# A change to a kernel

A Trainium2 kernel in Tile. Each change is traced through the code before it is run; then its result is given, and at the end why.

## The inputs

From the reference program:

~~~python
D_MODEL = 2048
BATCH = 1
SEQ = 256
DEPTH = 1
HEAD_DIM = 128
A_Q_HEADS = 8
A_KV_HEADS = 2
A_GROUP = A_Q_HEADS // A_KV_HEADS
A_HALF_WINDOW = 128
A_BLOCK = 128
B_PATTERNS = ((128, 1), (512, 4), (2048, 16))
B_N_GROUPS = len(B_PATTERNS)
B_HEADS_PER_GROUP = 4
B_HEADS = B_N_GROUPS * B_HEADS_PER_GROUP
B_BLOCK = 64
N_BUCKETS = 32
MAX_DISTANCE = 1024
N_BIAS_HEADS = A_Q_HEADS + B_HEADS
A_Q_W = A_Q_HEADS * HEAD_DIM
A_KV_W = A_KV_HEADS * HEAD_DIM
B_W = B_HEADS * HEAD_DIM
B_OUT_W = B_HEADS_PER_GROUP * HEAD_DIM
IN_PROJ_W = A_Q_W + 2 * A_KV_W + 3 * B_W + 2 * D_MODEL
D_FF = 11 * D_MODEL // 4
CONV_WIDTH = 3
PLE_DIM = 256
RMS_EPS = 1e-6
NEG_INF = -1e30
kernel_name = "hybrid_gated_window_dilated_encoder"
_drawn_inputs = setup_inputs
def setup_inputs(seed: int = 0) -> dict:
    key = jax.random.key(seed)
    ks = jax.random.split(key, 20)
    f32 = jnp.float32
    def nrm(k, shape, scale):
        return jax.random.normal(k, shape, f32) * scale
    def gain(k, shape):
        return 1.0 + 0.05 * jax.random.normal(k, shape, f32)
    return {
        "x": nrm(ks[0], (BATCH, SEQ, D_MODEL), 1.0),
        "p": nrm(ks[1], (DEPTH, BATCH, SEQ, PLE_DIM), 1.0),
        "rel_bias_table": nrm(ks[2], (N_BUCKETS, N_BIAS_HEADS), 0.5),
        "attn_norm": gain(ks[3], (DEPTH, D_MODEL)),
        "w_in": nrm(ks[4], (DEPTH, D_MODEL, IN_PROJ_W), D_MODEL ** -0.5),
        "sink_a": nrm(ks[5], (DEPTH, A_Q_HEADS), 0.5),
        "w_branch_a": nrm(ks[6], (DEPTH, A_Q_W, D_MODEL), A_Q_W ** -0.5),
        "w_branch_b": nrm(ks[7], (DEPTH, B_OUT_W, D_MODEL), B_OUT_W ** -0.5),
        "w_out": nrm(ks[8], (DEPTH, D_MODEL, D_MODEL), D_MODEL ** -0.5),
        "ffn_norm": gain(ks[9], (DEPTH, D_MODEL)),
        "w_ffn_gate": nrm(ks[10], (DEPTH, D_MODEL, D_FF), D_MODEL ** -0.5),
        "w_ffn_up": nrm(ks[11], (DEPTH, D_MODEL, D_FF), D_MODEL ** -0.5),
        "conv_w": nrm(ks[12], (DEPTH, CONV_WIDTH, D_FF), CONV_WIDTH ** -0.5),
        "conv_b": nrm(ks[13], (DEPTH, D_FF), 0.02),
        "w_ffn_down": nrm(ks[14], (DEPTH, D_FF, D_MODEL), D_FF ** -0.5),
        "ple_norm": gain(ks[15], (DEPTH, D_MODEL)),
        "w_ple_gate": nrm(ks[16], (DEPTH, D_MODEL, D_MODEL), D_MODEL ** -0.5),
        "w_ple_proj": nrm(ks[17], (DEPTH, PLE_DIM, D_MODEL), PLE_DIM ** -0.5),
        "final_norm": gain(ks[18], (D_MODEL,)),
    }
def setup_inputs(seed=0):
    import zlib
    import numpy as np
    out = dict(_drawn_inputs(seed))
    spreads = {}
    factors = {'attn_norm': 6.223, 'sink_a': 8.0, 'conv_b': 25.226, 'ple_norm': 54.928, 'ffn_norm': 6.725}
    for name, (base, spread) in spreads.items():
        noise = np.random.default_rng([zlib.crc32(name.encode()), seed]).standard_normal(out[name].shape)
        drawn = base * np.exp(spread * noise) if base else spread * noise
        out[name] = __import__('jax').numpy.asarray(drawn.astype(out[name].dtype))
    for name, factor in factors.items():
        out[name] = (out[name] * factor).astype(out[name].dtype)
    return out
~~~

## The kernel

This version passes the check below. Parts that the changes do not touch are left out, as marked.

~~~python
import math
from contextlib import ExitStack
import numpy as np
import concourse.bass as bass
import concourse.tile as tile
from concourse import mybir
from concourse._compat import with_exitstack
F32 = mybir.dt.float32
FR = mybir.dt.float32r
AF = mybir.ActivationFunctionType
ALU = mybir.AluOpType
AX = mybir.AxisListType
P = 128
T = 256
D = 2048
KC = D // P
HD = 128
QH, KVH = 8, 2
GRP = QH // KVH
HALF_A = 128
PATTERNS = ((128, 1), (512, 4), (2048, 16))
NG, HG = 3, 4
BH = NG * HG
NH = QH + BH
NBUCK = 32
# ... lines 26 to 32 stand in the diff
PIECE = 16
SUB = 8
AW = 3 * P
BW = T + 1
HALVES = [slice(t * P, (t + 1) * P) for t in range(2)]
TWINS = [slice(t, T, 2) for t in range(2)]
GELU_C = math.sqrt(2.0 / math.pi)
QA, KA, VA = 0, 8, 10
QB, KB, VB = 12, 24, 36
GA, GB = 48, 64
def _bucket(rel):
    half = NBUCK // 2
    exact = half // 2
    n = np.abs(rel)
    side = np.where(rel > 0, half, 0)
    nf = np.maximum(n, 1).astype(np.float64)
    large = exact + (np.log(nf / exact) / math.log(MAXD / exact) * (half - exact)).astype(np.int64)
    return side + np.where(n < exact, n, np.minimum(large, half - 1))
def _plan():
    def project(kind, i, n):
        jobs.append((kind, i, n))
    jobs = []
    for g in range(KVH):
        project("k", g, KA + g)
    for h in range(FIRST - KVH):
        project("q", h, QA + h)
    jobs.append(("v", (0, 1), (VA, VA + 1)))
    for h in range(FIRST - KVH, QH):
        project("q", h, QA + h)
    for j in range(HG):
        if j % 2 == 0:
            jobs.append(("v", (KVH + j, KVH + j + 1), (VB + j, VB + j + 1)))
        for g in range(NG):
            project("k", KVH + g * HG + j, KB + g * HG + j)
        far = [g * HG + j for g in range(1, NG)]
        jobs.append(("v", tuple(KVH + i for i in far), tuple(VB + i for i in far)))
        for g in range(NG):
            project("q", QH + g * HG + j, QB + g * HG + j)
    return jobs
# ... lines 72 to 92 stand in the diff
        stages[stage] = range(len(pieces), len(pieces) + len(items) // PIECE)
        for i in range(0, len(items), PIECE):
            pieces.append(("f", items[i:i + PIECE]))
    def quads(stage, n0, n1, pattern, k0=0):
        stages[stage] = range(len(pieces), len(pieces) + len(pattern))
        for i, c in enumerate(pattern):
            a, b = k0 + 2 * i, k0 + 2 * i + 1
            pieces.append((c, [(n0, a), (n1, a), (n1, b), (n0, b)]))
    def wide(stage, n, chunks):
        stages[stage] = range(len(pieces), len(pieces) + chunks // 4)
        for k in range(0, chunks, 4):
            pieces.append(("w", [(n, k + i) for i in range(4)]))
    a = [("w_in", k, j[2]) for k in range(KC) for j in _JOBS[:FIRST]]
    for _, _, n in _JOBS[FIRST:]:
# ... lines 107 to 127 stand in the diff
        pieces.append(("s", [(n0, 0), (n1, 0), (n1, 1), (n0, 1)]))
    quads("G0", ("w_ple_gate", 0), ("w_ple_gate", WIDE), ALT)
    for s in (2, 3):
        wide("G%d" % s, ("w_ple_gate", s * WIDE), KC)
    return pieces, stages
_PIECES, _STAGES = _pieces()
_NPIECES = len(_PIECES)
def _unit_list():
    units, of = [], []
    for p, (kind, _) in enumerate(_PIECES):
        if p == 0:
            cuts = [("n", a * P, b * P) for a, b in ((0, 3), (3, 7), (7, 11), (11, PIECE))]
# ... lines 140 to 146 stand in the diff
_UNITS, _UNITS_OF = _unit_list()
_FBLOCKS = [(u, o) for p, (kind, _) in enumerate(_PIECES) if kind == "f" for u in _UNITS_OF[p]
            for o in range((_UNITS[u][3] - _UNITS[u][2]) // P)]
# ... lines 150 to 155 stand in the diff
    const = ctx.enter_context(tc.tile_pool(name="const", bufs=1))
    wpool = ctx.enter_context(tc.tile_pool(name="wpool", bufs=1))
    big = ctx.enter_context(tc.tile_pool(name="big", bufs=1))
    dram = ctx.enter_context(tc.tile_pool(name="dram", bufs=1, space=bass.MemoryType.DRAM))
    ps = ctx.enter_context(tc.tile_pool(name="ps", bufs=1, space=bass.MemoryType.PSUM))
    sc = ctx.enter_context(tc.tile_pool(name="sc", bufs=2))
    BANK = {"M2": 0, "M3": 1, "M4": 2, "M1": 3, "M7": 4, "M5": 5, "M6": 6, "P22": 7}
    RING = {"acc": (0, 1, 2), "sp": (3, 4), "pt": (5, 6), "misc": (7,), "e": (0, 1, 2, 3, 5, 6, 4)}
    turns = {"acc": 1}
    def bank(which, *shape):
        if which in RING:
            n = turns.get(which, 0)
            turns[which] = n + 1
            which = RING[which][n % len(RING[which])]
        else:
            which = BANK[which]
        return ps.tile(list(shape) or [P, 2 * T], F32, name="bank", tag="b%d" % which, bufs=1)
    x = big.tile([P, KC, T], F32, name="x", tag="R1")
    cl = const.tile([P, 4 * KC + 4 * FC + QH], F32, name="cl")
    nc.scalar.dma_start(x[:, 0:1, :], xt[:, 0:1, :])
    nc.scalar.dma_start(cl[:, :KC], cols[:, :KC])
    ident = const.tile([P, P], F32, name="ident")
    ones = const.tile([P, P], F32, name="ones")
    nc.vector.memset(ones, 1.0)
# ... lines 180 to 182 left out
    nc.scalar.activation(warm, mhalf, AF.Tanh)
    idle = bank("misc", P, P)
    for _ in range(WARM):
        nc.tensor.matmul(idle, ones, ones, start=True, stop=True)
    def gain(i, n):
        return cl[:, i * KC + n:i * KC + n + 1]
    def tap(i, f):
        return cl[:, 4 * KC + i * FC + f:4 * KC + i * FC + f + 1]
    sinks = cl[:, 4 * KC + 4 * FC:]
    raws, made = {}, {}
    state = {"raw": 0, "unit": 0, "at": 0, "early": True,
             "u": RINGS["u"], "v": RINGS["v"]}
    def load(r, a=0, b=PIECE):
        if a == 0:
            raws[r] = wpool.tile([P, PIECE * P], F32, name="raw", bufs=3)
        nc.sync.dma_start(raws[r][:, a * P:b * P], wts[r][:, a * P:b * P])
        state["raw"] = r + 1
    def produce():
        u = state["unit"]
        p, kind, a, b = _UNITS[u]
# ... lines 203 to 209 stand in the diff
            nc.vector.tensor_tensor(q[2], q[2], q[0], op=ALU.subtract)
            nc.vector.tensor_tensor(q[3], q[3], q[2], op=ALU.subtract)
        src = raw[:, a:b]
        pool = wpool if ring == "u" else held["tok"]
# ... lines 214 to 227 stand in the diff
        while state["unit"] <= u:
            produce()
# ... lines 230 to 236 stand in the diff
        hi, lo = weights(u)
        w = slice(o * P, (o + 1) * P)
        nc.tensor.matmul(acc, hi[:, w], m, start=first, stop=False, skip_group_check=True)
        nc.tensor.matmul(acc[:, T:], lo[:, w], m[:, :T], start=False, stop=last, skip_group_check=True)
        state["at"] += 1
        if o == _LAST_OF[u]:
            drop(u)
    def product(i, moving, n, ring):
        acc = bank(ring)
        for k in range(n):
            run_due(i, k)
            block(acc, moving(k), k == 0, k == n - 1)
        return acc
    def value_product(i, paired):
        accs = [bank("acc") for _ in range(2)]
        for k in range(KC):
            run_due(i, k)
            u, o = _FBLOCKS[state["at"]]
            hi, lo = (w[:, o * P:(o + 2) * P] for w in weights(u))
            for t, acc in enumerate(accs):
                tokens = (TWINS if paired else HALVES)[t]
                xh, xl = (hs[:, k, c:c + T][:, tokens] for c in (0, T))
                nc.tensor.matmul(acc[:, :T], xh, hi, start=(k == 0), stop=False)
                nc.tensor.matmul(acc[:, :T], xh, lo, start=False, stop=False)
                nc.tensor.matmul(acc[:, :T], xl, hi, start=False, stop=(k == KC - 1))
            state["at"] += 2
            if o + 1 == _LAST_OF[u]:
                drop(u)
        return accs
    def thirds(acc, stationary, w, first, last):
        (sh, sl), (wh, wl) = stationary, w
        nc.tensor.matmul(acc, sh, wh, start=first, stop=False)
        nc.tensor.matmul(acc, sh, wl, start=False, stop=False)
        nc.tensor.matmul(acc, sl, wh, start=False, stop=last)
    def part(m, t):
        return [m[:, c + t * P:c + (t + 1) * P] for c in (0, T)]
    def quad_stage(stage, moving, combos=None, tags=("M2", "M3", "M4", "P22")):
        pieces = list(_STAGES[stage])
        accs, left = {}, {}
        held["accs"] = accs
        def acc(name):
            if name not in accs:
                accs[name] = bank(name)
                return accs[name], True
# ... lines 281 to 287 stand in the diff
            left[name] -= 1
            thirds(a, stationary, w, first, left[name] == 0)
        def cut(u, i):
            return [w[:, i * WIDE:(i + 1) * WIDE] for w in weights(u)]
        for i, p in enumerate(pieces):
# ... lines 293 to 299 stand in the diff
                    w = cut(us[c], n if c == 0 else 1 - n)
                    put(tags[2 * t + n], part((a, b)[c], t), w)
                drop(us[0])
                drop(us[1])
# ... lines 304 to 312 stand in the diff
                    if gone is not None:
                        drop(us[gone])
        return accs
    def wide_stage(stage, moving, names, joint=1):
        pieces = list(_STAGES[stage])
        accs = [bank(name) for name in names]
        alone = len(pieces) - joint
        for i, span in [(i, 1) for i in range(alone)] + [(alone, joint)]:
            g = 0
            for t in range(2):
                for c in range(4 * span):
                    run_due(stage, i, g)
                    g += 1
                    u = _UNITS_OF[pieces[i + c // 4]][c % 4 // 2]
                    w = [h[:, c % 2 * WIDE:(c % 2 + 1) * WIDE] for h in weights(u)]
                    k = 4 * i + c
                    thirds(accs[t], part(moving(k), t), w, k == 0, k == 4 * len(pieces) - 1)
                    if t and c % 2:
                        drop(u)
# ... lines 332 to 341 stand in the diff
            nc.vector.scalar_tensor_tensor(u, acc[:, :T], scale, t, op0=ALU.mult, op1=ALU.add)
        return u
    def halves(dst, src):
        nc.scalar.activation(dst[:, :T], src, AF.Copy)
        nc.vector.tensor_tensor(dst[:, T:], src, dst[:, :T].bitcast(F32), op=ALU.subtract)
    def gained(dst, src, g):
        nc.scalar.activation(dst[:, :T], src, AF.Copy, scale=g)
        nc.vector.scalar_tensor_tensor(dst[:, T:], src, g, dst[:, :T].bitcast(F32),
                                       op0=ALU.mult, op1=ALU.subtract)
# ... lines 351 to 357 stand in the diff
        nc.vector.tensor_scalar(v, s, 1.0 / D, EPS, op0=ALU.mult, op1=ALU.add)
        r = sc.tile([P, n], F32, name="rr", bufs=4)
# ... lines 360 to 373 stand in the diff
            rc[key] = root(sums(total, columns), len(columns))
            dg = diagonal(rc[key])
            at(i[1], spread, key, dg)
        at(i[0], ask)
    due, rt, rc, held = {}, {}, {}, {}
    def at(i, f, *a):
        due.setdefault(i, []).append((f, a))
    def run_due(*i):
        for f, a in due.pop(i, []):
            f(*a)
        if i[0] == "B0" and i[1] < 4:
            for k in range(2):
                run_due(NA + i[1], 2 * i[2] + k)
    att = ExitStack()
    ap_ = att.enter_context(tc.tile_pool(name="att", bufs=2))
    ya = big.tile([P, QH, 2 * T], FR, name="ya")
    yb = big.tile([P, HG, 2 * T], FR, name="yb")
    hs = big.tile([P, KC, 2 * T], FR, name="hs", tag="R0")
    tot = ap_.tile([P, T], F32, name="tot", bufs=1)
    oh = ap_.tile([NBUCK, 2 * T], F32, name="oh", tag="near", bufs=1)
    tb = sc.tile([NBUCK, NH], F32, name="tb", bufs=1)
    mk = ap_.tile([NH, 2 * T], F32, name="mk", tag="s1", bufs=2)
# ... lines 396 to 420 left out
    ready = done = 0
    for step in order:
        if len(step) == 3:
            produce()
        else:
            for k in range(*step):
                gained(hs[:, k, :], x[:, k, :], gain(0, k))
            ready = step[1]
# ... lines 429 to 442 left out
    rows = ap_.tile([NH, 2 * T], F32, name="rows", tag="s1", bufs=2)
    keep(nc.vector.tensor_tensor(rows, b, mk, op=ALU.add))
# ... lines 445 to 449 left out
    def bias(h0, n):
# ... lines 451 to 454 left out
        nc.sync.dma_start(dst, bass.AP(tensor=hold.tensor, offset=hold.offset + h0 * 2 * T,
                                       ap=lines + [[2 * T, n], [1, dst.shape[-1]]]))
    def view(a, offset, *dims):
        return bass.AP(tensor=a.tensor, offset=a.offset + offset, ap=[a.ap[0], *([step, n] for step, n in dims)])
    def paired(a, back=False):
        return view(a, T - 1, (-1, P), (-P, 2)) if back else view(a, 0, (1, P), (P, 2))
    def pairs(a):
        return view(a, 0, (2, P), (1, 2))
    qs, ks, vs = {}, {}, {}
    def thrice(out, stationary, moving, first=True, last=True):
# ... lines 465 to 522 left out
    def values(w, heads, y):
# ... lines 524 to 527 left out
        for g, (_, k) in enumerate(heads[1:]):
# ... lines 529 to 531 left out
        row = ya[:, y] if y < QH else yb[:, y - QH]
        hi, lo = row[:, :T], row[:, T:]
        if len(heads) == 1:
            ov = o[:, ::-1]
        else:
            ov, hi, lo = paired(o, True), pairs(hi), pairs(lo)
        nc.scalar.activation(hi, ov, AF.Copy)
        nc.vector.tensor_tensor(lo, ov, hi.bitcast(F32), op=ALU.subtract)
# ... lines 540 to 547 left out
    def after(job, i, acc, u=None):
        kind, n = job[0], job[1]
# ... lines 550 to 598 left out
    for i, job in enumerate(_JOBS):
        kind, n = job[:2]
        if i < FIRST:
            firsts[i] = gather(firsts[i], SCALE if kind == "q" else 1.0,
                               ap_.tile([P, T], F32, name="first", tag="k", bufs=7), keep)
            continue
        if i == FIRST:
            rms([(START, 6), (START, 12)], tot, 0, HALVES + TWINS)
            for c, (h0, h) in enumerate([(0, 4), (4, 4), (8, 4), (12, 4), (16, 4)]):
                at(((FIRST, 8), (START + 1, 8), (START + 3, 8), (START + 5, 8), (START + 7, 8))[c], bias, h0, h)
        if kind == "v":
            acc = value_product(i, n[0] >= KVH + HG)
        else:
            acc = product(i, lambda k: hs[:, k, :], KC, "acc")
        if i == FIRST:
            for e in range(FIRST):
                late = max(e - KVH, 0)
                at((START + late, 5 if late else 13), after, _JOBS[e], START, None, firsts[e])
            at((START, 13), after, job, START, acc)
        else:
            after(job, i, acc)
    held["out"] = "M1"
    cut = [slice(n * WIDE, (n + 1) * WIDE) for n in range(4)]
    def open_tok():
        att.close()
        held["tok"] = ctx.enter_context(tc.tile_pool(name="tok", bufs=1))
# ... lines 625 to 641 stand in the diff
            finish(t, n, held["accs"][names[2 * t + n]])
        at((stage, last, 0), first)
# ... lines 644 to 657 stand in the diff
        nc.vector.tensor_tensor(f[:, 1], f[:, 0], x11, op=ALU.subtract)
        nc.vector.tensor_tensor(f[:, 3], x12, f[:, 1], op=ALU.subtract)
        s = tok.tile([P, 2, 4, P], FR, name="S", tag="S%d" % tag)
        nc.scalar.activation(s[:, 0], f, AF.Copy)
        nc.vector.tensor_tensor(s[:, 1], f, s[:, 0].bitcast(F32), op=ALU.subtract)
# ... lines 663 to 669 stand in the diff
    def turn_back(which, pair, dst, src, scale):
        p = bank(which, P, 2, T)
        for k in range(2):
            for t in range(2):
                nc.tensor.transpose(p[:, k, t * P:(t + 1) * P], src(t)[:, k * P:(k + 1) * P], ident)
        if scale is None:
            d = dst[:, 2 * pair:2 * pair + 2]
            nc.scalar.activation(d[:, :, :T], p, AF.Copy, scale=0.5)
            nc.vector.scalar_tensor_tensor(d[:, :, T:], p, 0.5, d[:, :, :T].bitcast(F32),
                                           op0=ALU.mult, op1=ALU.subtract)
        else:
            for k in range(2):
                gained(dst[:, 2 * pair + k, :], p[:, k], gain(scale, 2 * pair + k))
    def merged_pair(which, pair, c):
        turn_back(which, pair, held["merged"], lambda t: c[t][:, pair % 2 * T:(pair % 2 + 1) * T], None)
    def merged_turns(stage, j, c):
        for i, when in enumerate(((stage, 0, 3), (stage, 1, 1))):
            at(when, merged_pair, "P22", 2 * j + i, c)
    def halved(r):
# ... lines 689 to 711 stand in the diff
        for half, (stage, y, names) in enumerate((("ba%d" % j, ya, ("M1", "M6")), ("bb%d" % j, yb, ("M7", "M5")))):
            accs = wide_stage(stage, lambda k: y[:, k, :], names)
            for t in range(2):
                m = c[t][:, cut[half]]
                nc.vector.scalar_tensor_tensor(m, m, 1.0, accs[t], op0=ALU.add, op1=ALU.mult)
                if half:
                    nc.vector.tensor_tensor(c[t][:, cut[0]], c[t][:, cut[0]], m, op=ALU.add)
        merged_turns("B%d" % (j + 1) if j < 3 else "D0", j, c)
    xr = big.tile([P, 2, D], F32, name="xr", tag="ya")
    def load_rows(n):
        nc.sync.dma_start(xr[:, :, cut[n]], xrow[:, :, cut[n]])
    def residual(stage, s, moving, key, square):
        wide = slice(2 * s * WIDE, 2 * (s + 1) * WIDE)
        def ready():
            for t in range(2):
                nc.vector.tensor_tensor(xr[:, t, wide], xr[:, t, wide], held["c"][t], op=ALU.add)
        def finish(t, n, a):
            r = xr[:, t, cut[2 * s + n]]
            nc.vector.tensor_tensor(r, r, a, op=ALU.add)
# ... lines 731 to 737 stand in the diff
        q = sc.tile([P, 2], F32, name="rs")
        nc.vector.tensor_tensor(q, held["ssq"][:, 0], held["ssq"][:, 1], op=ALU.add)
        return root(q, 2)
    for n in range(4):
        at(("D0", n + 1, 0), load_rows, n)
    at(("D0", 2, 4), combine, "merged", held["merged"], 6, 2)
    held["ssq"] = sc.tile([P, 2, 2], F32, name="ssq")
    residual("D0", 0, lambda k: held["merged"][:, k, :], "merged", True)
# ... lines 746 to 820 stand in the diff
    gains = last[:, 2 * D:]
    nc.sync.dma_start(gains, gainrow)
    for pair, which in enumerate(("M2", "M3", "M4", "P22")):
        at(("pp0", 0, 4 + pair), rows_pair, which, 4 + pair, pl, 2)
# ... lines 825 to 840 stand in the diff
        for e in range(4):
            at(("pp%d" % s, 0, 2 * e + 2), lambda e: project(e // 2, e % 2, held["accs"][names[e]]), e)
        quad_stage("pp%d" % s, Rows, tags=names)
        run_due("pp%d" % s, 0, 8)
    ssq = sc.tile([P, 2, 4], F32, name="ssq3", bufs=1)
    def ple(t, n, a, c):
        r = xr[:, t, cut[n]]
        nc.scalar.activation(c, a, AF.Tanh, scale=held["rp"][:, t:t + 1])
        nc.vector.scalar_tensor_tensor(c, c, 1.0, ph[:, t, cut[n]], op0=ALU.add, op1=ALU.mult)
        nc.vector.tensor_tensor(r, r, c, op=ALU.add)
        nc.scalar.activation(c, r, AF.Square, accum_out=ssq[:, t, n:n + 1])
        nc.vector.tensor_tensor(r, r, gains[:, cut[n]], op=ALU.mult)
    def first_rows(t, n, a):
        c = held["c"][t][:, cut[n]]
        nc.vector.tensor_tensor(c, a, c, op=ALU.add)
        ple(t, n, c, c)
    quads("G0", lambda k: pl[:, k, :], lambda i: combos["pl", i], first_rows)
    c = outputs()
    for a, t in zip(wide_stage("G2", lambda k: pl[:, k, :], ("M1", "M7")), range(2)):
        ple(t, 2, a, c[t][:, cut[0]])
    accs = wide_stage("G3", lambda k: pl[:, k, :], ("M5", "M6"), 2)
    known = sc.tile([P, 2], F32, name="known", bufs=1)
    nc.vector.tensor_reduce(known, ssq[:, :, :3], axis=AX.X, op=ALU.add)
    nc.vector.tensor_scalar(known, known, D * EPS, None, op0=ALU.add)
    for t in range(2):
        ple(t, 3, accs[t], c[t][:, cut[1]])
        v = sc.tile([P, 1], F32, name="v3")
        nc.vector.tensor_scalar(v, ssq[:, t, 3:], known[:, t:t + 1], 1.0 / D, op0=ALU.add, op1=ALU.mult)
        r = sc.tile([P, 1], F32, name="r3")
        nc.gpsimd.tensor_tensor(r, v, mhalf[:, :1], op=ALU.pow)
        for n in range(4):
            row = xr[:, t, cut[n]]
# ... lines 873 to 878 left out
def _layout(inputs):
# ... lines 880 to 882 left out
    wts = np.empty((_NPIECES, P, PIECE * P), f)
    for i, (kind, items) in enumerate(_PIECES):
# ... lines 885 to 888 left out
        wts[i] = np.concatenate(cols, axis=1)
# ... lines 890 to 892 left out
    pt = np.asarray(inputs["p"])[0, 0].T.reshape(2, P, T).transpose(1, 0, 2)
# ... lines 894 to 911 left out
def kernel(**inputs):
# ... lines 913 to 916 left out
    for name, a in _layout(inputs).items():
        a = np.ascontiguousarray(a)
        arrays[f"in_{name}"] = a
        args.append(nc.dram_tensor(f"in_{name}", a.shape, mybir.dt.from_np(a.dtype), kind="ExternalInput").ap())
    args.append(nc.dram_tensor("out_0", (P, 2, D), F32, kind="ExternalOutput").ap())
# ... lines 922 to 926 left out
~~~

## The check

Each version is built for the chip and then run in the instruction-level simulator with its race detector on. The run must end, and the outputs must be finite and agree with the reference within bounds. A version can fail by a data race, a semaphore race, a deadlock, NaN or inf, wrong values, a read of memory that it has not written, or a refusal by the build. The simulator fills memory that was never written with NaN and refuses most reads of bytes that still belong to an earlier tile. Tile gives a tile its slot at its first write; tiles of one tag take their slots in the order in which the code first writes them, while other ready work may be reordered; a deadlock over slots is found when the kernel is built.

## Change 1, to the kernel above

~~~diff
--- before.py
+++ after.py
@@ -26,7 +26,6 @@
 MAXD = 1024
 FF = 11 * D // 4
 FC = FF // P
-FHALF = FC // 2
 EPS = 1e-6
 NEG = -1e30
 SCALE = HD ** -0.5
@@ -72,21 +71,15 @@
 FIRST = 7
 START = FIRST + 1
 WARM = 9
-JOINT = 4
 WIDE = 2 * T
 _JOBS = _plan()
 NA = len(_JOBS)
 ALT = "SsSsSsSs"
-DOWN = "SsSsSsSsSss"
-STANDARD = "s" * 8
-def _ffn(half):
-    jobs = []
-    for f in range(FHALF + 1):
-        if f < FHALF:
-            jobs.append(("g", half * FHALF + f))
-        if f:
-            jobs.append(("u", half * FHALF + f - 1))
-    return jobs
+FIRST_GATES = "ssssSsSs"
+OUTPUT = "SdSdSdSd"
+MLP = "SSdsdSds"
+DOWN = ("SSsSsSsSssss", "SSsSsSsSss")
+MLP_GROUPS = (range(0, 6), range(6, 11))
 def _pieces():
     pieces, stages = [], {}
     def blocks(stage, items):
@@ -107,21 +100,17 @@
         a += [("w_in", k, c) for k in range(KC) for c in (n if isinstance(n, tuple) else (n,))]
     blocks("A", a)
     for j in range(4):
-        quads("B%d" % j, ("w_in", GA * P + j * WIDE), ("w_in", GB * P + j * WIDE), ALT if j else STANDARD)
+        quads("B%d" % j, ("w_in", GA * P + j * WIDE), ("w_in", GB * P + j * WIDE), ALT if j else FIRST_GATES)
         wide("ba%d" % j, ("w_branch_a", j * WIDE), QH)
         wide("bb%d" % j, ("w_branch_b", j * WIDE), HG)
     for s in range(2):
-        quads("D%d" % s, ("w_out", 2 * s * WIDE), ("w_out", (2 * s + 1) * WIDE), ALT)
-    for half in range(2):
-        names = {"g": "w_ffn_gate", "u": "w_ffn_up"}
-        jobs = [(names[kind], f) for kind, f in _ffn(half)]
-        joint = 0 if half else JOINT
-        e = [(name, k, f) for k in range(KC) for name, f in jobs[:joint]]
-        e += [(name, k, f) for name, f in jobs[joint:] for k in range(KC)]
-        blocks("E%d" % half, e)
+        quads("D%d" % s, ("w_out", 2 * s * WIDE), ("w_out", (2 * s + 1) * WIDE), OUTPUT)
+    for half, groups in enumerate(MLP_GROUPS):
+        for g in groups:
+            quads("E%d" % g, ("w_ffn_gate", g * WIDE), ("w_ffn_up", g * WIDE), MLP)
         for s in range(2):
             quads("F%d%d" % (half, s), ("w_ffn_down", 2 * s * WIDE), ("w_ffn_down", (2 * s + 1) * WIDE),
-                  DOWN, half * FHALF)
+                  DOWN[half], 4 * groups[0])
     for s in range(2):
         stages["pp%d" % s] = [len(pieces)]
         n0, n1 = ("w_ple_proj", 2 * s * WIDE), ("w_ple_proj", (2 * s + 1) * WIDE)
@@ -140,7 +129,7 @@
         elif kind == "S":
             cuts = [("n", 0, WIDE), ("n", 2 * WIDE, 4 * WIDE), ("T13", 0, 2 * WIDE), ("T24", 2 * WIDE, 4 * WIDE)]
         else:
-            cuts = [("n", 0, 2 * WIDE), ("n", 2 * WIDE, 4 * WIDE)]
+            cuts = [("n", 0, 2 * WIDE), ("d" if kind == "d" else "n", 2 * WIDE, 4 * WIDE)]
         of.append(list(range(len(units), len(units) + len(cuts))))
         units += [(p, *cut) for cut in cuts]
     return units, of
@@ -150,6 +139,7 @@
 _LAST_OF = {u: o for u, o in _FBLOCKS}
 _EARLY = [0] + list(np.cumsum([_LAST_OF[u] + 1 for u in range(40)]))
 RINGS = {"u": 6, "v": 2}
+HELD_TAGS = ({"act": (1, 2, 0, 3, 4), "next": (1, 2, 0)}, {"act": (3, 4, 0, 1, 2), "next": (3, 4, 0, 1)})
 @with_exitstack
 def _encoder(ctx: ExitStack, tc, xt, pt, xrow, cols, gainrow, table, onehot, mask, ident_in, wts, out):
     nc = tc.nc
@@ -203,7 +193,7 @@
         while state["raw"] < min(p + 3, _NPIECES):
             load(state["raw"])
         raw = raws[p]
-        ring = "u" if kind == "n" else "v"
+        ring = "u" if kind in "nd" else "v"
         if kind == "T13":
             q = [raw[:, i * WIDE:(i + 1) * WIDE] for i in range(4)]
             nc.vector.tensor_tensor(raw[:, :2 * WIDE], raw[:, WIDE:3 * WIDE], raw[:, :2 * WIDE], op=ALU.subtract)
@@ -214,14 +204,19 @@
         hi = pool.tile([P, b - a], FR, name=ring + "h", bufs=RINGS[ring])
         lo = pool.tile([P, b - a], FR, name=ring + "l", bufs=RINGS[ring])
         nc.scalar.activation(hi, src, AF.Copy)
-        nc.vector.tensor_tensor(lo, src, hi.bitcast(F32), op=ALU.subtract)
+        if kind == "d":
+            nc.scalar.activation(lo, src, AF.Copy, scale=-1.0)
+            nc.gpsimd.dma_start(lo, wts[p][:, a:b], accum_op=ALU.add)
+        else:
+            nc.vector.tensor_tensor(lo, src, hi.bitcast(F32), op=ALU.subtract)
         made[u] = (hi, lo)
         state["unit"] = u + 1
         state[ring] -= 1
     def pump():
         while not state["early"] and state["unit"] < len(_UNITS):
             p, kind = _UNITS[state["unit"]][:2]
-            if state["u" if kind == "n" else "v"] <= 0 or kind != "n" and "tok" not in held:
+            ring = "u" if kind in "nd" else "v"
+            if state[ring] <= 0 or ring == "v" and "tok" not in held:
                 break
             produce()
     def weights(u):
@@ -230,7 +225,7 @@
         return made[u]
     def drop(u):
         del made[u]
-        state["u" if _UNITS[u][1] == "n" else "v"] += 1
+        state["u" if _UNITS[u][1] in "nd" else "v"] += 1
         pump()
     def block(acc, m, first, last):
         u, o = _FBLOCKS[state["at"]]
@@ -281,7 +276,7 @@
             return accs[name], False
         for p in pieces:
             kind = _PIECES[p][0]
-            for name in (list(tags) * 2 if kind == "s" else ["M1", "M7", "M5", "M6", "M2", "M3", "M4"]):
+            for name in (list(tags) * 2 if kind in "sd" else ["M1", "M7", "M5", "M6", "M2", "M3", "M4"]):
                 left[name] = left.get(name, 0) + 1
         def put(name, stationary, w):
             a, first = acc(name)
@@ -293,7 +288,7 @@
             kind = _PIECES[p][0]
             us = _UNITS_OF[p]
             a, b = moving(2 * i), moving(2 * i + 1)
-            if kind == "s":
+            if kind in "sd":
                 for g in range(8):
                     run_due(stage, i, g)
                     t, n, c = g // 4, g // 2 % 2, g % 2
@@ -304,9 +299,10 @@
             else:
                 s = combos(i)
                 sums = [(s[:, 0, e], s[:, 1, e]) for e in range(4)]
+                plain = [("M2", part(b, 0), 1, 1, None), ("M3", sums[3], 1, 0, 1)]
+                mixed = [("M7", sums[2], 2, 1, None), ("M5", sums[0], 2, 0, 2), ("M6", sums[1], 3, 0, None)]
                 for g, (name, stationary, u, c, gone) in enumerate((
-                        ("M1", part(a, 0), 0, 0, 0), ("M7", sums[2], 2, 1, None), ("M5", sums[0], 2, 0, 2),
-                        ("M6", sums[1], 3, 0, None), ("M2", part(b, 0), 1, 1, None), ("M3", sums[3], 1, 0, 1),
+                        ("M1", part(a, 0), 0, 0, 0), *(plain + mixed if i else mixed + plain),
                         ("M4", part(b, 1), 3, 1, 3))):
                     run_due(stage, i, g)
                     put(name, stationary, cut(us[u], c))
@@ -332,10 +328,10 @@
         return accs
     keep = tc.keep_in_program_order
     def gather(acc, scale=1.0, u=None, keep=lambda ins: ins):
-        t = sc.tile([P, T], F32, name="t")
+        t = ap_.tile([P, T], F32, name="t")
         keep(nc.scalar.activation(t, acc[:, T:], AF.Copy, scale=scale))
         if u is None:
-            u = sc.tile([P, T], F32, name="u")
+            u = ap_.tile([P, T], F32, name="u")
         if scale == 1.0:
             nc.vector.tensor_tensor(u, acc[:, :T], t, op=ALU.add)
         else:
@@ -351,7 +347,7 @@
     def sums(total, columns):
         s = bank("misc", P, len(columns))
         for c, tokens in enumerate(columns):
-            nc.tensor.matmul(s[:, c:c + 1], total[:, tokens], ones[:, :1], start=True, stop=True)
+            keep(nc.tensor.matmul(s[:, c:c + 1], total[:, tokens], ones[:, :1], start=True, stop=True))
         return s
     def root(s, n):
         v = sc.tile([P, n], F32, name="rv")
@@ -360,14 +356,14 @@
         nc.gpsimd.tensor_tensor(r, v, mhalf[:, :n], op=ALU.pow)
         return r
     def diagonal(r):
-        dg = sc.tile([P, T], F32, name="rdg", bufs=1)
+        dg = ap_.tile([P, T], F32, name="rdg", bufs=1)
         for t in range(2):
             nc.vector.tensor_scalar(dg[:, t * P:(t + 1) * P], ident, r[:, t:t + 1], None, op0=ALU.mult)
         return dg
     def spread(key, dg):
         b = bank("misc", P, T)
         nc.tensor.matmul(b, ones, dg, start=True, stop=True)
-        rt[key] = sc.tile([P, T], F32, name="rms", bufs=1)
+        rt[key] = ap_.tile([P, T], F32, name="rms", bufs=1)
         nc.scalar.activation(rt[key], b, AF.Copy)
     def rms(i, total, key, columns=HALVES):
         def ask():
@@ -625,17 +621,16 @@
     def outputs():
         held["c"] = [held["tok"].tile([P, 2 * WIDE], F32, name="c", tag="c%d" % (t + 1)) for t in range(2)]
         return held["c"]
-    def row_sums(stage, last, finish, strassen=True, ready=None):
+    def row_sums(stage, last, finish, ready=None):
         names = ("M2", "M3", "M4", "P22")
         def first():
             c = outputs()
-            if strassen:
-                a = held["accs"]
-                nc.scalar.activation(c[0][:, cut[0]], a["M1"], AF.Copy)
-                nc.vector.tensor_tensor(c[0][:, cut[1]], a["M6"], c[0][:, cut[0]], op=ALU.add)
-                nc.vector.tensor_tensor(c[1][:, cut[0]], a["M7"], c[0][:, cut[1]], op=ALU.add)
-                nc.vector.tensor_tensor(c[0][:, cut[1]], a["M5"], c[0][:, cut[1]], op=ALU.add)
-                nc.vector.tensor_tensor(c[1][:, cut[1]], a["M5"], c[1][:, cut[0]], op=ALU.add)
+            a = held["accs"]
+            nc.scalar.activation(c[0][:, cut[0]], a["M1"], AF.Copy)
+            nc.vector.tensor_tensor(c[0][:, cut[1]], a["M6"], c[0][:, cut[0]], op=ALU.add)
+            nc.vector.tensor_tensor(c[1][:, cut[0]], a["M7"], c[0][:, cut[1]], op=ALU.add)
+            nc.vector.tensor_tensor(c[0][:, cut[1]], a["M5"], c[0][:, cut[1]], op=ALU.add)
+            nc.vector.tensor_tensor(c[1][:, cut[1]], a["M5"], c[1][:, cut[0]], op=ALU.add)
             if ready:
                 ready()
         def end(t, n):
@@ -644,14 +639,14 @@
         for t in range(2):
             for n in range(2):
                 at((stage, last, 2 * (2 * t + n + 1)), end, t, n)
-    def quads(stage, moving, combos, finish, strassen=True, ready=None):
+    def quads(stage, moving, combos, finish, ready=None):
         last = len(_STAGES[stage]) - 1
-        row_sums(stage, last, finish, strassen, ready)
+        row_sums(stage, last, finish, ready)
         quad_stage(stage, moving, combos)
         run_due(stage, last, 8)
     def sums_of(u, tag):
         tok = held["tok"]
-        f = tok.tile([P, 4, P], F32, name="cmb")
+        f = tok.tile([P, 4, P], F32, name="cmb", tag="cc")
         x11, x21, x12, x22 = (u[:, k, t * P:(t + 1) * P] for k in range(2) for t in range(2))
         nc.vector.tensor_tensor(f[:, 0], x21, x22, op=ALU.add)
         nc.vector.tensor_tensor(f[:, 2], x11, x21, op=ALU.subtract)
@@ -663,7 +658,7 @@
         return s
     combos = {}
     def combine(key, m, pair, tag):
-        u = held["tok"].tile([P, 2, T], F32, name="pair", bufs=2)
+        u = held["tok"].tile([P, 2, T], F32, name="ut")
         both = m[:, 2 * pair:2 * pair + 2].bitcast(F32)
         nc.vector.tensor_tensor(u, both[:, :, :T], both[:, :, T:], op=ALU.add)
         combos[key, pair] = sums_of(u, tag)
@@ -689,23 +684,22 @@
         h = sc.tile([P, 2], F32, name="rh")
         nc.vector.tensor_scalar(h, r[:, :2], 0.5, None, op0=ALU.mult)
         return h
-    at(("B0", 4, 0), open_tok)
-    for i in range(0, 8, 2):
-        at(("B0", 4 + i // 2, 4), combine, "hs", hs, i, i // 2)
+    at(("B0", 3, 0), open_tok)
+    for i, when in ((4, (3, 1)), (6, (3, 6)), (0, (5, 2)), (2, (7, 2))):
+        at(("B0", *when), combine, "hs", hs, i, i // 2)
     rh = halved(rc[0])
     for j in range(4):
         def gated(t, n, a):
             c = held["c"][t][:, cut[n]]
-            if j:
-                nc.vector.tensor_tensor(c, a, c, op=ALU.add)
-                a = c
+            nc.vector.tensor_tensor(c, a, c, op=ALU.add)
+            a = c
             nc.scalar.activation(c, a, AF.Tanh, scale=rh[:, t:t + 1])
         if j == 1:
             at(("ba1", 0, 0), combine, "merged", held["merged"], 0, 4)
         if j == 3:
             at(("B3", 2, 4), combine, "merged", held["merged"], 2, 0)
             at(("B3", 4, 4), combine, "merged", held["merged"], 4, 1)
-        quads("B%d" % j, lambda k: hs[:, k, :], lambda i: combos["hs", i], gated, j > 0)
+        quads("B%d" % j, lambda k: hs[:, k, :], lambda i: combos["hs", i], gated)
         if j == 0:
             held["merged"] = big.tile([P, KC, 2 * T], FR, name="merged", tag="R1")
         c = held["c"]
@@ -731,7 +725,7 @@
             if n and square:
                 nc.scalar.activation(held["c"][t], xr[:, t, wide], AF.Square,
                                      accum_out=held["ssq"][:, s, t:t + 1])
-        quads(stage, moving, lambda i: combos[key, i], finish, True, ready)
+        quads(stage, moving, lambda i: combos[key, i], finish, ready)
     def rows_pair(which, pair, dst, scale):
         turn_back(which, pair, dst, lambda t: xr[:, t, pair * T:(pair + 1) * T], scale)
     def rows_root():
@@ -746,75 +740,111 @@
     hf = big.tile([P, KC, 2 * T], FR, name="hf", tag="R0")
     for pair, when in enumerate((("D1", 0, 2), ("D1", 0, 5), ("D1", 1, 0), ("D1", 1, 3))):
         at(when, rows_pair, "P22", pair, hf, 1)
+    at(("D1", 1, 2), combine, "hf", hf, 0, 3)
+    at(("D1", 2, 4), combine, "hf", hf, 1, 4)
     residual("D1", 1, lambda k: held["merged"][:, k, :], "merged", True)
-    for pair, which in enumerate(("M2", "M3", "M4", "P22")):
-        at(("E0", 2 + pair), rows_pair, which, 4 + pair, hf, 1)
-    def norm_columns():
-        at(("E0", 11), spread, 1, diagonal(rows_root()))
-    at(("E0", 8), norm_columns)
+    def rows_scale():
+        held["r1"] = rows_root()
+        held["r1"] = (held["r1"], halved(held["r1"]))
+    def rows_combine(stage, pairs, tags, when):
+        for pair, tag, i in zip(pairs, tags, when):
+            at((stage, *i), combine, "hf", hf, pair, tag)
+    mlp_pairs = [i for i, c in enumerate(MLP) if c == "S"]
+    for pair, when in enumerate((("E0", 0, 2), ("E0", 0, 5), ("E0", 1, 0), ("E0", 1, 3))):
+        at(when, rows_pair, "P22", 4 + pair, hf, 1)
+    at(("E0", 4, 0), rows_scale)
+    at(("E0", 2, 4), combine, "hf", hf, 5, 0)
     def activation_row(k):
-        k %= FHALF
-        tile, k = (held["act"][0], k) if k < 16 else (held["act"][1], k - 16) if k < 20 else (held["act"][2], k - 20)
-        return tile[:, k, :]
-    def mlp(kind, n, acc):
-        tok = held["tok"]
-        if kind == "g":
-            if n % 2 == 0:
-                held["gw"] = tok.tile([P, 4, T], F32, name="gw", tag="c%d" % (n // 2 % 2 + 1))
-            c, w = (held["gw"][:, 2 * (n % 2) + i] for i in range(2))
-            u = gather(acc)
-            nc.vector.tensor_tensor(u, u, rt[1], op=ALU.mult)
-            nc.vector.tensor_scalar(c, u, tap(1, n), tap(3, n), op0=ALU.mult, op1=ALU.add)
-            nc.vector.scalar_tensor_tensor(c[:, 1:], u[:, :-1], tap(0, n), c[:, 1:], op0=ALU.mult, op1=ALU.add)
-            nc.vector.scalar_tensor_tensor(c[:, :-1], u[:, 1:], tap(2, n), c[:, :-1], op0=ALU.mult, op1=ALU.add)
-            nc.scalar.activation(w, c, AF.Square)
-            nc.vector.tensor_scalar(w, w, 0.044715, 1.0, op0=ALU.mult, op1=ALU.add)
-            nc.vector.tensor_tensor(w, w, c, op=ALU.mult)
-            nc.scalar.activation(w, w, AF.Tanh, scale=GELU_C)
-            nc.vector.scalar_tensor_tensor(c, w, 1.0, c, op0=ALU.add, op1=ALU.mult)
-            held["gelu", n] = c
-        else:
-            if n % 2 == 0:
-                held["pair"] = tok.tile([P, 2, T], F32, name="pair", bufs=2)
-            u = gather(acc, u=held["pair"][:, n % 2])
-            nc.vector.scalar_tensor_tensor(u, u, 0.5, rt[1], op0=ALU.mult, op1=ALU.mult)
-            nc.vector.tensor_tensor(u, u, held.pop(("gelu", n)), op=ALU.mult)
-            halves(activation_row(n), u)
-            pair = n % FHALF // 2
-            if n % 2 and DOWN[pair] == "S":
-                combos["act", pair] = sums_of(held["pair"], pair // 2)
-    for half in range(2):
+        i = k // 16 if k < 20 else 2
+        return held["act"][i][:, k - (0, 16, 20)[i], :]
+    def turned(n, pair, c):
+        p = bank("P22", P, 2, T)
+        for k in range(2):
+            for t in range(2):
+                at_ = n * WIDE + pair * T + k * P
+                nc.tensor.transpose(p[:, k, t * P:(t + 1) * P], c[t][:, at_:at_ + P], ident)
+        u = held["tok"].tile([P, 2, T], F32, name="ut" if n else "gt", bufs=1 if n else 2)
+        nc.scalar.activation(u, p, AF.Copy)
+        return u
+    def mixer(f, g):
+        c = held["tok"].tile([P, 2, T], F32, name="cc")
+        for k in range(2):
+            nc.scalar.activation(c[:, k], g[:, k], AF.Identity, scale=tap(1, f + k), bias=tap(3, f + k))
+            nc.vector.scalar_tensor_tensor(c[:, k, 1:], g[:, k, :-1], tap(0, f + k), c[:, k, 1:],
+                                           op0=ALU.mult, op1=ALU.add)
+            nc.vector.scalar_tensor_tensor(c[:, k, :-1], g[:, k, 1:], tap(2, f + k), c[:, k, :-1],
+                                           op0=ALU.mult, op1=ALU.add)
+        nc.scalar.activation(g, c, AF.Square, scale=math.sqrt(0.044715))
+        nc.vector.scalar_tensor_tensor(g, g, 1.0, c, op0=ALU.add, op1=ALU.mult)
+        nc.scalar.activation(g, g, AF.Tanh, scale=GELU_C)
+        nc.vector.scalar_tensor_tensor(c, g, 1.0, c, op0=ALU.add, op1=ALU.mult)
+        return c
+    def mixed(half, k, c, u):
+        nc.vector.tensor_tensor(u, u, c, op=ALU.mult)
+        for i in range(2):
+            row = activation_row(k + i)
+            if i == 0:
+                both = bass.AP(tensor=row.tensor, offset=row.offset, ap=[row.ap[0], [2 * T, 2], [1, 2 * T]])
+                nc.scalar.activation(both[:, :, :T], u, AF.Copy)
+                nc.vector.tensor_tensor(both[:, :, T:], u, both[:, :, :T].bitcast(F32), op=ALU.subtract)
+        if k // 2 in held["early"]:
+            combos["act", k // 2] = sums_of(u, held["early"][k // 2])
+    def group_turns(half, g, stage, c):
+        k = 4 * (g - MLP_GROUPS[half][0])
+        got = {}
+        def gate(pair):
+            got[pair] = turned(0, pair, c)
+            if pair == 0:
+                got["c"] = mixer(4 * g, got[0])
+        def up(pair):
+            u = turned(1, pair, c)
+            mixed(half, k + 2 * pair, got["c"], u)
+            if pair == 0:
+                got["c"] = mixer(4 * g + 2, got[1])
+        for f, pair, when in ((gate, 0, (0, 3)), (gate, 1, (0, 6)), (up, 0, (1, 1)), (up, 1, (1, 5))):
+            at((stage, *when), f, pair)
+    for half, groups in enumerate(MLP_GROUPS):
+        n_down = len(DOWN[half])
+        down_pairs = [i for i, c in enumerate(DOWN[half]) if c == "S"]
+        tags = HELD_TAGS[half]
+        held["early"] = dict(zip(down_pairs, tags["act"][:2]))
         held["act"] = [big.tile([P, 16, 2 * T], FR, name="act", tag="R1"),
                        big.tile([P, 4, 2 * T], FR, name="act1", tag="yb"),
-                       held["tok"].tile([P, 2, 2 * T], FR, name="act2")]
-        jobs = _ffn(half)
-        joint = 0 if half else JOINT
-        stage = "E%d" % half
-        accs = [bank(which) for which in ("M1", "M5", "M6", "M7")[:joint]]
-        for k in range(KC if joint else 0):
-            run_due(stage, k)
-            for a in accs:
-                block(a, hf[:, k, :], k == 0, k == KC - 1)
-        for (kind, n), a in zip(jobs, accs):
-            mlp(kind, n, a)
-        turns["e"] = 0
-        for kind, n in jobs[joint:]:
-            mlp(kind, n, product(stage, lambda k: hf[:, k, :], KC, "e"))
+                       held["tok"].tile([P, 4, 2 * T], FR, name="act2")]
         if half:
-            pr = held["tok"].tile([P, 2, T], F32, name="pair", bufs=2)
+            held["act_before"] = None
+        for g in groups:
+            def scaled(t, n, a):
+                c = held["c"][t][:, cut[n]]
+                nc.vector.tensor_tensor(c, a, c, op=ALU.add)
+                nc.scalar.activation(c, c, AF.Copy, scale=held["r1"][n][:, t:t + 1])
+            quads("E%d" % g, lambda k: hf[:, k, :], lambda i: combos["hf", i], scaled)
+            group_turns(half, g, "E%d" % (g + 1) if g != groups[-1] else "F%d0" % half, held["c"])
+        def late(pair, tag):
+            u = held["tok"].tile([P, 2, T], F32, name="ut")
+            rows = [activation_row(2 * pair + i).bitcast(F32) for i in range(2)]
+            for i in range(2):
+                nc.vector.tensor_tensor(u[:, i], rows[i][:, :T], rows[i][:, T:], op=ALU.add)
+            combos["act", pair] = sums_of(u, tag)
+        for pair, tag, when in zip(down_pairs[2:], tags["act"][2:], ((0, 0), (1, 0), (2, 0))):
+            at(("F%d0" % half, *when), late, pair, tag)
+        if half:
+            pr = held["tok"].tile([P, 2, T], F32, name="ut")
             nc.scalar.dma_start(pr, pt)
-            ph_, pl_ = ([sc.tile([P, T], FR, name=name) for _ in range(2)] for name in ("t", "u"))
-            for k in range(2):
-                nc.scalar.activation(ph_[k], pr[:, k], AF.Copy)
-                nc.vector.tensor_tensor(pl_[k], pr[:, k], ph_[k].bitcast(F32), op=ALU.subtract)
+            ph_, pl_ = (held["tok"].tile([P, 2, T], FR, name="pw", tag="gt", bufs=2) for _ in range(2))
+            nc.scalar.activation(ph_, pr, AF.Copy)
+            nc.vector.tensor_tensor(pl_, pr, ph_.bitcast(F32), op=ALU.subtract)
             held["ssq"] = sc.tile([P, 2, 2], F32, name="ssq")
         residual("F%d0" % half, 0, activation_row, "act", half)
         if half:
             pl = big.tile([P, KC, 2 * T], FR, name="pl", tag="R0")
             for pair, when in enumerate((("F11", 0, 2), ("F11", 0, 5), ("F11", 1, 0), ("F11", 1, 3))):
                 at(when, rows_pair, "P22", pair, pl, 2)
-            at(("F11", 2, 4), combine, "pl", pl, 0, 0)
-            at(("F11", 4, 4), combine, "pl", pl, 2, 1)
+            at(("F11", 2, 4), combine, "pl", pl, 0, tags["next"][0])
+            at(("F11", 4, 4), combine, "pl", pl, 2, tags["next"][1])
+        else:
+            for pair, tag, when in zip(mlp_pairs, tags["next"], ((2, 4), (4, 4), (6, 4))):
+                at(("F01", *when), combine, "hf", hf, pair, tag)
         residual("F%d1" % half, 1, activation_row, "act", half)
     last = big.tile([P, 6 * 2 * WIDE], F32, name="last", tag="R1")
     ph = last[:, :2 * D].rearrange("p (t c) -> p t c", t=2)
@@ -825,16 +855,16 @@
     def ple_root():
         held["rp"] = halved(rows_root())
     at(("pp1", 0, 0), ple_root)
-    at(("pp1", 0, 4), combine, "pl", pl, 4, 2)
-    at(("G0", 1, 4), combine, "pl", pl, 6, 3)
+    at(("pp1", 0, 4), combine, "pl", pl, 4, HELD_TAGS[1]["next"][2])
+    at(("G0", 1, 4), combine, "pl", pl, 6, HELD_TAGS[1]["next"][3])
     names = ("M1", "M6", "M7", "M5")
     class Rows:
         def __init__(self, k):
             self.k = k
         def __getitem__(self, i):
             c = i[1]
-            h = (ph_, pl_)[c.start >= T][self.k]
-            return h[:, c.start % T:c.start % T + P]
+            h = (ph_, pl_)[c.start >= T]
+            return h[:, self.k, c.start % T:c.start % T + P]
     for s in range(2):
         def project(t, n, a):
             nc.scalar.activation(ph[:, t, cut[2 * s + n]], a, AF.Copy, scale=0.5)
~~~

### Trace

1. Hunks in order.
- Constants: `FHALF`, `_ffn`, `JOINT` go. `FIRST_GATES`, `OUTPUT`, `MLP`, two `DOWN` strings and `MLP_GROUPS` come in.
- `_pieces`: B0 uses `FIRST_GATES`, D uses `OUTPUT`, E becomes eleven quad stages, and F gets 12 and 10 pieces.
- `_unit_list`: the second unit of a "d" piece has kind "d". `HELD_TAGS` is new.
- `produce`/`pump`/`drop`: kind "d" uses the "u" ring, with `lo` made by ScalarE and an accumulating gpsimd DMA.
- `quad_stage`: "d" runs like "s", and the product order changes for i > 0.
- `gather`, `diagonal`, `spread`: tiles move from `sc` to `ap_`. `sums` gets `keep`.
- `row_sums`/`quads`: the `strassen` flag goes.
- `sums_of`: `f` gets tag "cc". `combine`: name "ut", one buffer.
- B0: `open_tok` and the hs combines move earlier.
- MLP: rewritten in token rows with `turned`, `mixer`, `mixed`, `group_turns`, `late`. `pr`, `ph_` and `pl_` move to tags "ut" and "gt".

2. Counts. D_FF = 5632 = 44 chunks. Groups 0..5 give 24 chunks, 12 pieces, and `DOWN[0]` has 12 letters. Groups 6..10 give 20 chunks, 10 pieces, and `DOWN[1]` has 10 letters. `k0 = 4 * groups[0]` is 0 and 24. `activation_row` splits 16 + 4 + 4, and `act2` has 4 rows. MLP has 8 letters for 16 chunks. These agree.

3. The "d" unit. Does `lo` hold the right value? `lo` starts at -round(src), then `nc.gpsimd.dma_start(lo, wts[p][:, a:b], accum_op=ALU.add)` adds the fp32 source. The slice is 1024:2048 of piece p, the same bytes as `src`. Accumulate and cast both belong to the GpSimd queue by the Trainium skill's DMA page, so the engine is right. Whether rounding to float32r comes before or after the add is not stated there; this stays open. The two writes of `lo` are ordered by the tile dependency.

4. Product order. For i > 0: M1 (u0, dropped), M2 and M3 (u1, dropped after M3), M7 and M5 (u2, dropped after M5), M6 and M4 (u3, dropped after M4). No unit is used after its drop. For i = 0 the order is the old one. `left` is counted by name, so the order does not matter to it.

5. Does B0 without the flag read M1, M5, M6, M7 before they are written? `FIRST_GATES = "ssssSsSs"` has S at pieces 4 and 6, and `first` runs at (7, 0). The banks are complete by then. The combines for 4 and 6 come at (3,1) and (3,6), before pieces 4 and 6; those for 0 and 2 come at (5,2) and (7,2), before B1.

6. P22 as transpose bank. In E1..E5 and E7..E10 the transposes run at (0,3), (0,6), (1,1), (1,5), and in E0 at (0,2), (0,5), (1,0), (1,3). The first P22 accumulation is in piece 2 at g = 6, since `t, n = g // 4, g // 2 % 2`. In D1 the last transpose is at (1,3), before (1,6). The group is not yet open, so it cannot be disturbed.

7. S tags. hf pairs 0, 1, 5 sit in S3, S4, S0 through E0..E5. Early act pairs 0, 1 take S1, S2. Late pairs 3, 5, 7 take S0, S3, S4 in F00, after hf's last use in E5. In F01, hf goes to S1 at (2,4), S2 at (4,4), S0 at (6,4), after pieces 0, 1, 3 used them. Half 1 mirrors this with (3,4,0,1,2). No overlap is found.

8. MLP arithmetic. Scale r on gates and 0.5·r on ups; the square is scaled by sqrt(0.044715), then (g+1)·c, tanh, (tanh+1)·c. This matches the old formula. The tap index 4g + k is global while the row index is local. `rows_scale` at (E0,4,0) follows D1's sums and precedes `scaled` in piece 7.

9. Slot order of "cc" and "ut". Both are in `tok`, with `bufs=1`. `turned` picks `name="ut" if n else "gt"` under one variable, and `pw` asks for `tag="gt"`, so an unnamed tag follows the name. `mixer`'s `name="cc"` then shares its slot with `f` in `sums_of`. Within an E stage: gate(0) at (0,3) writes cc; up(0) at (1,1) writes ut, runs `nc.vector.tensor_tensor(u, u, c, op=ALU.mult)`, and only afterwards calls `sums_of`. In that order the cc tile has been read for the last time, so it closes for E1..E5.

10. Does the same hold in F00? For g = 5, the turns go to stage "F00": gate(0) at (0,3), gate(1) at (0,6), up(0) at (1,1), up(1) at (1,5). The late calls come from `zip(down_pairs[2:], tags["act"][2:], ((0, 0), (1, 0), (2, 0)))`. With down_pairs = [0,1,3,5,7], this is pair 3 at (0,0), pair 5 at (1,0), pair 7 at (2,0).
- (0,0): `late` takes ut and cc and finishes with both.
- (0,3): `mixer` writes cc, call it C. Its last reader is the multiply in up(0).
- (1,0): `late(5)` writes ut, call it U1, then `sums_of` needs cc for F.
- (1,1): up(0) needs ut for U2, then multiplies U2 by C.

F cannot be written until C is released. C is released by the multiply of U2 and C. U2 cannot be written until U1 is released, and U1 is released by the adds that read it into F. F again waits for C. Each tag has one slot, and first writes follow code order, so U2 cannot overtake U1. The cycle is closed: F → C → U2 → U1 → F.

11. Can reordering break it? Moving other ready work frees neither slot. Placing up(0) ahead of late(5) would need U2 before U1 in tag "ut", which the tag order forbids. F10 repeats the same pattern with group 10. Elsewhere, E0's combine at (2,4) and the F01 combines have no live C.

12. Remaining places. `gather`, `spread` and `diagonal` have no printed caller after `att.close()`, since the MLP no longer uses them. `pr` takes ut after E10, and its reads follow at once. The SBUF total cannot be formed because of omitted lines.

13. Weighing. The ut/cc cycle in F00 is certain on every schedule if the tag follows the name, as the code's own use suggests, and it is found when the kernel is built. The float32r accumulating DMA is a lesser, unsettled risk of refusal or lost precision. The forecast is a slot deadlock at the build.

Verdict before the run: it deadlocks (chance of passing: 8 in 100).

### Result

The version deadlocked.

~~~text
DeadlockException: Deadlock detected!
Tile bank_8384 (needed by I-8385, InstMatmult from kernel.py::765) is waiting for a slot of tag 'b7' of pool 'ps' (bufs=1); all of that tag's slots are held by bank_8344.
Tile ut_8349 (needed by I-8350, InstActivation from kernel.py::767) is waiting for a slot of tag 'ut' (without tag= or offset=, a tile's tag is its name) of pool 'tok' (bufs=1); all of that tag's slots are held by ut_8330.
Tile cmb_8333 (needed by I-8335, InstTensorTensor from kernel.py::652) is waiting for a slot of tag 'cc' of pool 'tok' (bufs=1); all of that tag's slots are held by cc_8272.
Tile uh_8498 (needed by I-8500, InstActivation from kernel.py::206) is waiting for a slot of tag 'uh' (without tag= or offset=, a tile's tag is its name) of pool 'wpool' (bufs=6); all of that tag's slots are held by uh_8312, uh_8316, uh_8406, uh_8410, uh_8456, uh_8494.
Tile raw_8526 (needed by I-8527, InstDMACopy from kernel.py::188) is waiting for a slot of tag 'raw' (without tag= or offset=, a tile's tag is its name) of pool 'wpool' (bufs=3); all of that tag's slots are held by raw_8404, raw_8450, raw_8492.
If the tiles on a line above must be live at the same time, raise bufs= for their tag or give some of them another tag.
  line 952, in kernel: with tile.TileContext(nc) as tc:
~~~

## Trying a fix

Step 10 holds: `cmb_8333` needs `cc_8272`, whose reader waits for `ut_8349` behind `ut_8330`; `bank_8384` waits behind that on b7. Delay pair 5 past both live cc tiles. Likewise `ph_` and `pl_` fill both gt slots before F10's gates, so they must follow F10.

~~~diff
--- before.py
+++ after.py
@@ -827,6 +827,9 @@
                 nc.vector.tensor_tensor(u[:, i], rows[i][:, :T], rows[i][:, T:], op=ALU.add)
             combos["act", pair] = sums_of(u, tag)
-        for pair, tag, when in zip(down_pairs[2:], tags["act"][2:], ((0, 0), (1, 0), (2, 0))):
+        for pair, tag, when in zip(down_pairs[2:], tags["act"][2:], ((0, 0), (1, 6), (2, 0))):
             at(("F%d0" % half, *when), late, pair, tag)
+        if half:
+            held["ssq"] = sc.tile([P, 2, 2], F32, name="ssq")
+        residual("F%d0" % half, 0, activation_row, "act", half)
         if half:
             pr = held["tok"].tile([P, 2, T], F32, name="ut")
@@ -835,7 +838,4 @@
             nc.scalar.activation(ph_, pr, AF.Copy)
             nc.vector.tensor_tensor(pl_, pr, ph_.bitcast(F32), op=ALU.subtract)
-            held["ssq"] = sc.tile([P, 2, 2], F32, name="ssq")
-        residual("F%d0" % half, 0, activation_row, "act", half)
-        if half:
             pl = big.tile([P, KC, 2 * T], FR, name="pl", tag="R0")
             for pair, when in enumerate((("F11", 0, 2), ("F11", 0, 5), ("F11", 1, 0), ("F11", 1, 3))):
~~~

At (1, 6) the second turn at (1, 5) has read its cc tile, and piece 5 still comes later. Piece 1 is S in both down strings, so g reaches 6. After F10 no gate needs gt, and pp0 is still ahead. No tile grows or is added. The accumulating DMA into float32r and the values are untested until the build ends, which is the main risk left. Chance of passing: 77 in 100.

The patched version passed the check.

The run confirms that the patched version builds and passes in the simulator; it was not run on a chip. The patch cures the slot cycle by moving pair 5 from `(1, 0)` to `(1, 6)`. It gives up that sum's earlier place, and the earlier load and split of `pr`. Both moves ran together, so the `gt` hunk is not proven alone.

## Why change 1 failed

The rule that decides: tiles of one tag are first written in code order, as the check says, and a slot is reused only when its holder has had its last use, here a read. So up(0) cannot pass the late sum in `ut`.

Before the change `pair` had two buffers, `cmb` had a tag of its own, and the gate rows lay in c1 and c2.

The same rule gives a second cycle, recounted from the code and named by no run. `ph_` and `pl_` took both `gt` buffers before F10 and are read for the last time in pp1. Group 10's gates, first written later, would wait for them, while the later products wait behind F10 and F11. Before the change these halves used the tags `t` and `u` of `sc`, after the last `gather` of the MLP.

On a chip. The build stops while the instructions are being ordered, so no program exists and nothing reaches a chip.

The trace in hindsight. Step 10 decided it, and its cycle holds. One line of step 1 is false: only the hs combines of pairs 4 and 6 move earlier, from (6,4) and (7,4) to (3,1) and (3,6), while those of pairs 0 and 2 move later, from (4,4) and (5,4) to (5,2) and (7,2). Step 5 has the new places right, and the slip does not touch the verdict.

Step 12 is incomplete: it follows `pr` in "ut" but not `pw` in "gt", whose two buffers stay held until pp1, so it misses a second cycle in F10. The patched version does not have it.

The accumulating DMA into float32r, doubted in steps 3 and 13, stands unchanged in the patched version, so the build accepts it and the values stay within bounds in the simulator; the order of rounding and add remains open. Step 12 left the space sum unformed because lines are left out; the patched version builds.

To carry over. When scheduled callbacks share tags with few buffers, list each tag's first writes in code order across interleaved callbacks and check that no tile is held for a reader that itself waits, directly or through other tags, for a later claim on that tile's slot. Do this for every shared tag, including tiles allocated before a stage but read only after it.
